# A change to a kernel

A Trainium2 kernel in raw Bass for eight cores. Each change is traced through the code before it is run; then its result is given, and at the end why.

## The inputs

From the reference program:

~~~python
D_MODEL = 1024
BATCH = 32
SEQ = 256
DEPTH = 2
DEC_BATCH = 2
DEC_SEQ = 2048
PAST_LEN = 512
GRID_W = 64
N_MIXERS = 2
N_HEADS = 16
HEAD_DIM = D_MODEL // N_HEADS
N_FOURIER_GROUPS = 4
FOURIER_GROUP = D_MODEL // N_FOURIER_GROUPS
WIN_ROWS_MAX = 8
WIN_COLS = 16
D_FF = -(-8 * D_MODEL // (3 * 256)) * 256
N_FOURIER_LAYERS = (DEPTH + N_MIXERS - 1) // N_MIXERS
N_NA_LAYERS = DEPTH // N_MIXERS
N_NORMS = 4
EPS = 1e-6
Q_BLOCK = 128
NEG_INF = -1e30
def setup_inputs(seed: int = 0) -> dict:
    key = jax.random.key(seed)
    ks = jax.random.split(key, 16)
    f32 = jnp.float32
    n = lambda k, shape, s: (jax.random.normal(k, shape, f32) * s)
    return {
        "x_prompt": n(ks[0], (BATCH, SEQ, D_MODEL), 1.0),
        "x_sample": n(ks[1], (DEC_BATCH, DEC_SEQ, D_MODEL), 1.0),
        "c": n(ks[2], (DEC_BATCH, D_MODEL), 1.0),
        "cache_k": n(ks[3], (DEC_BATCH, N_NA_LAYERS, PAST_LEN, N_HEADS, HEAD_DIM), 1.0),
        "cache_v": n(ks[4], (DEC_BATCH, N_NA_LAYERS, PAST_LEN, N_HEADS, HEAD_DIM), 1.0),
        "c_ctx": n(ks[5], (D_MODEL,), 1.0),
        "ada_w": n(ks[6], (DEPTH, D_MODEL, 6 * D_MODEL), 0.5 * D_MODEL ** -0.5),
        "ada_b": n(ks[7], (DEPTH, 6 * D_MODEL), 0.02),
        "norm_g": 1.0 + n(ks[8], (DEPTH, N_NORMS, D_MODEL), 0.01),
        "fourier_w_out": n(ks[9], (N_FOURIER_LAYERS, D_MODEL, D_MODEL), D_MODEL ** -0.5),
        "na_w_qkv": n(ks[10], (N_NA_LAYERS, D_MODEL, 3 * D_MODEL), D_MODEL ** -0.5),
        "na_rpb": n(ks[11], (N_NA_LAYERS, N_HEADS, 2 * WIN_ROWS_MAX - 1, 2 * WIN_COLS - 1), 0.1),
        "na_w_out": n(ks[12], (N_NA_LAYERS, D_MODEL, D_MODEL), D_MODEL ** -0.5),
        "ffn_w_gate": n(ks[13], (DEPTH, D_MODEL, D_FF), D_MODEL ** -0.5),
        "ffn_w_up": n(ks[14], (DEPTH, D_MODEL, D_FF), D_MODEL ** -0.5),
        "ffn_w_down": n(ks[15], (DEPTH, D_FF, D_MODEL), D_FF ** -0.5),
    }
~~~

## The kernel

This version passes the check below. Parts that the changes do not touch are left out, as marked.

~~~python
import numpy as np
import ml_dtypes
from contextlib import ExitStack
from itertools import chain
import concourse.bass as bass
import concourse.mybir as mybir
from concourse.bass_utils import run_bass_kernel_spmd
F32 = mybir.dt.float32
BF16 = mybir.dt.bfloat16
AF = mybir.ActivationFunctionType
ALU = mybir.AluOpType
D = 1024
# ... lines 13 to 27 left out
    def up(self, key, by=1):
        assert key not in self.seen, (self.name, key)
        self.seen.add(key)
        self.n += by
        self.at[key] = self.n
        return self.sem, by
    def of(self, key):
        if self.counting:
            return self.sem, self.at.get(key, 1)
        return self.sem, self.at[key]
# ... lines 38 to 51 left out
    def tile(self, name):
        return self.tiles[self.number(name)]
    def ended(self, name, sig, key):
        self.end[self.idx.get(name, 0)] = (sig, key)
# ... lines 56 to 64 left out
def emit(nc, T, counting):
# ... lines 66 to 95 left out
    with ExitStack() as st_:
        banks = [st_.enter_context(nc.psum_tensor("ps%d" % i, [128, 512], F32))[:, :] for i in range(8)]
# ... lines 98 to 106 left out
        def ring(name, tiles):
            r = T.setdefault(("ring", name), Ring(len(tiles)))
            r.begin(tiles)
            return r
        MM, SQ, HT, QT, KT, SG, MSB = (sig[n] for n in ("mm", "sq", "hT", "qT", "kT", "sg", "msb"))
        LNV, RSTD, EVA, EVD, PROD, TN, XUP = (sig[n] for n in ("lnv", "rstd", "evA", "evD", "prod", "tn", "xup"))
        BIAS, DVEC, CAS, BBF, FDC, DCF = (sig[n] for n in ("bias", "dvec", "ca", "bbf", "fdc", "dcfix"))
        PT, LNR, REC, OO, STG = (sig[n] for n in ("pT", "lnr", "rec", "oO", "stg"))
        XN, XSQ, XLN, XRS, XAB, XUV, XU, XSC = (sig[n] for n in ("xn", "xsq", "xln", "xrs", "xab", "xuv", "xu", "xsc"))
        CST, SCT, SGD, KTS = sig["cst"], sig["sct"], sig["sgd"], sig["kTs"]
        L_C, L_G, L_B, L_S, L_F, L_XO, L_XH, L_DX, L_BMC, OUT = (
            sig[n] for n in ("l_c", "l_g", "l_b", "l_s", "l_f", "l_xo", "l_xh", "l_dx", "l_bmc", "out"))
        L_XP = [sig["l_xp%d" % i] for i in range(8)]
        L_D = [sig["l_d%d" % i] for i in range(4)]
        ones = sb("ones", 0, (128,))
        dft256 = sb("dft256", 256, (3, 2, 256))
        bmc = sb("bmc", 256, (512,))
        cT = sb("cT", 3328, (8, 2), F32)
        scT = sb("scT", 3392, (8, 2))
        adaB = sb("adaB", 3424, (2, 48), F32)
        gT = sb("gT", 3808, (8, 8), F32)
        scal = sb("scal", 4064, (8,), F32)
        modT = sb("modT", 4096, (4, 48), F32)
        dv = sb("dv", 4864, (4, 32), F32)
        bbf = sb("bbf", 5376, (8,))
        fdc = sb("fdc", 5408, (8,), F32)
        xss = sb("xss", 5472, (24,), F32)
        xln = sb("xln", 5568, (24,), F32)
        xrs = sb("xrs", 5664, (24,), F32)
        xsc = sb("xsc", 5760, (4, 4), F32)
        ident = sb("ident", 5824, (128,))
        O_XP, O_XSO, O_XSH, O_W8, O_WD, O_RS = 6144, 38912, 55296, 64512, 80896, 92160
        O_TN, O_SG, O_SQ, O_A, O_B, O_SA, O_SB, O_ACT = 96256, 102400, 106496, 108544, 124928, 141312, 157696, 166912
        eps_v = scal[:, 2:3]
        Xp = sb("Xp", O_XP, (8, 1024), F32)
        Xso = sb("Xso", O_XSO, (8, 512), F32)
        Xsh = sb("Xsh", O_XSH, (8, 288), F32)
        msb_t = {("p", 0): sb("msb_p0", O_A, (8, 512), F32), ("p", 1): sb("msb_p1", O_B, (8, 512), F32),
                 ("s", 0): sb("msb_s0", O_SA, (8, 512), F32), ("s", 1): sb("msb_s1", O_SB, (8, 288), F32)}
        hT_t = {("p", 0): sb("hT_p0", O_A, (8, 512)), ("p", 1): sb("hT_p1", O_B, (8, 512)),
                ("s", 0): sb("hT_s0", O_SA, (8, 512)), ("s", 1): sb("hT_s1", O_SB, (8, 288))}
        act_t = {"p.0": sb("act_p0", O_ACT, (NFC, 1024)), "s.0": sb("act_s0", O_ACT, (NFC, 800)),
                 "p.1": sb("act_p1", O_ACT, (NFC, 1024)), "s.1": sb("act_s1", O_ACT, (NFC, 512))}
        w8 = ring("w8", [sb("w8_%d" % i, O_W8 + 4096 * i, (2, 8, 128)) for i in range(4)])
        wd = ring("wd", [sb("wd_%d" % i, O_WD + 5632 * i, (NFC, 128)) for i in range(2)])
        wx = ring("wx", [sb("wx%d" % i, O_SB + 4096 * i, (2, 8, 128)) for i in range(2)] +
                  [sb("wx%d" % (2 + i), O_XSH + 4096 * i, (2, 8, 128)) for i in range(2)])
        wdx = ring("wdx", [sb("wdx%d" % i, O_ACT + 22528 + 5632 * i, (NFC, 128)) for i in range(4)])
        rst = ring("rst", [sb("rst%d" % i, O_RS + 2048 * i, (512,), F32) for i in range(2)])
        tn = ring("tn", [sb("tn%d" % i, O_TN + 2048 * i, (512,), F32) for i in range(3)])
        sg = ring("sg", [sb("sg%d" % i, O_SG + 2048 * i, (512,), F32) for i in range(2)])
        sq = ring("sq", [sb("sq%d" % i, O_SQ + 1024 * i, (512,)) for i in range(2)])
        psum = ring("psum", banks[0:4])
        sc = ring("sc", banks[4:6])
        ot = ring("ot", banks[6:7])
        st = ring("st", banks[7:8])
        AB_p = sb("AB_p", O_ACT, (4, 8, 512))
        AB_s = sb("AB_s", O_SA, (16, 800))
        fT_p = [sb("fT_p0", O_ACT + 32768, (8, 512)), sb("fT_p1", O_WD, (8, 512))]
        fT_s = sb("fT_s", O_ACT, (8, 800))
        CA_s = sb("CA_s", O_ACT + 29184, (16, 256))
        U_lo = sb("U_lo", O_XSO, (12, 1024))
        U_hi = sb("U_hi", O_ACT + 8192, (4, 1024))
        stage_at = [O_SA, O_SA + 4096, O_SA + 8192, O_SA + 12288, O_A + 8192, O_A + 12288, O_B + 8192, O_B + 12288,
                    O_SB, O_SB + 4096, O_TN, O_RS, O_SA, O_SA + 4096, O_SA + 8192, O_SA + 12288]
        stage = [sb("stage%d" % i, o, (1024,), F32) for i, o in enumerate(stage_at)]
        fold = sb("fold", O_ACT + 40960, (1024,), F32)
        spare = sb("spare", O_TN + 4096, (1024,))
        dfts = [sb("dfts%d" % i, O_ACT + 16384 + 3200 * i, (4, 400)) for i in range(4)]
        dftx = sb("dftx", O_SG, (4, 400))
        qT_p = sb("qT_p", O_ACT, (8, 1024))
        V_p = sb("V_p", O_ACT + 16384, (8, 1024))
        kT_p = [sb("kT_p0", O_A + 8192, (8, 512)), sb("kT_p1", O_B + 8192, (8, 512))]
        pt_p = ring("pt_p", [sb("pT_p%d" % i, O_ACT + 32768 + 2048 * i, (2, 512)) for i in range(2)])
        stg = ring("stg", [sb("stg%d" % i, (O_ACT + 36864 + 2048 * i) if i < 4 else O_SG + 2048, (512,), F32) for i in range(5)])
        rec_p = ring("rec_p", [sb("rec_p%d" % i, O_SG + 1024 * i, (256,), F32) for i in range(2)])
        qT_s = sb("qT_s", O_XSH, (8, 512))
        kT_s = [sb("kT_s0", O_SA + 8192, (8, 512)), sb("kT_s1", O_SB + 4608, (8, 288))]
        V_s = sb("V_s", O_ACT + 30720, (7, 1024))
        bm = ring("bm", [sb("bm0", O_SA, (3, 512)), sb("bm1", O_SA + 3072, (3, 512)),
                         sb("bm2", O_SB, (3, 512)), sb("bm3", O_B + 12288, (3, 512))])
        ck = ring("ck", [sb("ck0", O_SA + 6144, (512,)), sb("ck1", O_SA + 7168, (512,))])
        cv = ring("cv", [sb("cv0", O_SB + 3072, (4, 128)), sb("cv1", O_XSH + 8192, (4, 128))])
        pt_s = ring("pt_s", [sb("pT_s%d" % i, O_A + 8192 + 2048 * i, (2, 512)) for i in range(4)] +
                    [sb("pT_s%d" % (4 + i), O_B + 8192 + 2048 * i, (2, 512)) for i in range(2)])
        pt_c = sb("pT_c", O_B + 15360, (2, 8, 32))
        rec_s = ring("rec_s", [sb("rec_s%d" % i, O_RS + 2048 * i, (512,), F32) for i in range(2)])
        COND = {"p": 0, "s": 1}
        LAYER = {"f": 0, "0": 0, "a": 1, "1": 1}
        WID = {"p": (512, 512), "s": (512, 288)}
        OFF = (0, 512)
        PREV = {"0": "f", "a": "0", "1": "a", "e": "1"}
        def blks_of(stg_):
            return (0,) if stg_ in ("s.1", "s.e") else (0, 1)
        def outs_of(stg_):
            return (0,) if stg_ in ("s.a", "s.1") else (0, 1)
        def before(stage_):
            return stage_[0] + "." + PREV[stage_[2]]
        def X(g, c, blk):
            if g == "p":
                return Xp[:, c, blk * 512:(blk + 1) * 512]
            return Xsh[:, c] if blk else Xso[:, c]
        def width(g, blk):
            return WID[g][blk]
        def cols(g, blk):
            return slice(OFF[blk], OFF[blk] + WID[g][blk])
        def dvv(l, cd, kind):
            return dv[:, l * 2 + cd, kind * 8:(kind + 1) * 8]
        def mod(l, cd, a, b):
            return modT[:, l * 2 + cd, a:b]
        def gate_vec(stage_):
            l = LAYER[stage_[2]]
            return dvv(l, COND[stage_[0]], 1 if stage_[2] in "fa" else 3)
        def pre_vecs(stage_):
            l, cd = LAYER[stage_[2]], COND[stage_[0]]
            if stage_[2] in "fa":
                return dvv(l, cd, 0), mod(l, cd, 0, 8)
            return dvv(l, cd, 2), mod(l, cd, 24, 32)
        def pre_ring(nxt, blk):
            if nxt == "p.f":
                return ot if blk else st
            return sc if nxt == "s.1" else st
        def post_ring(blk):
            return ot if blk else st
        def landed(r, pre, name):
            return sig["%s_%d" % (pre, r.number(name))].of(name)
        def mod_units(l, part):
            return [(l, part, j) for j in MODJ]
        def u_tile(P, kind, q):
            i = (P * 2 + kind) * 4 + q
            return U_lo[:, i] if i < 12 else U_hi[:, i - 12]
        def norm_steps(nxt, two):
            return 31 if two else 22
        def local_parts(u):
            if u == 4:
                return ((0, 0, 0, 0, 256), (0, 384, 256, 256, 512))
            if u == 5:
                return ((0, 128, 0, 0, 384), (1, 0, 384, -1, -1))
            return ((0, 256, 0, 128, 512), (1, 128, 384, 384, 512))
        def halo_cols(ap):
            return ap.rearrange("p (r c) -> p r c", c=32)[:, :, 24:32]
        def corner_cols(ap):
            return ap.rearrange("p (r c) -> p r c", c=32)[:, 12:16, 24:32]
        def up_ring(stg_, fc):
# ... lines 251 to 256 stand in the diff
        def sparse(gen, k):
            for _ in gen:
                for _ in range(k):
                    yield
        MODS1 = mod_units(1, 0) + mod_units(1, 1)
        QUARTERS = (("c", 0), ("c", 1), ("t", 0), ("c", 2), ("t", 1), ("c", 3), ("t", 2), ("t", 3))
        def at_groups(gen, where, count):
            def step():
                if count[0] in where:
                    next(gen, None)
                count[0] += 1
            return step
        ACT_FOLD = (16, 19, 22, 25, 28, 31, 40, 43, 46, 52, 54, 56)
        DVE_FOLD = (24, 28, 32, 36, 40, 44) + tuple(range(48, 58))
        def start_steps(ml0, np0):
            count = [0]
            def step():
                if count[0] % 2 == 0:
                    next(ml0, None)
                if count[0] >= 4:
                    next(np0, None)
                count[0] += 1
            return step
        def qkv_step(nb, at, vb, share):
            def step():
                next(nb, None)
                if vb:
                    for _ in range(share):
                        next(at, None)
            return step
        def key_step(at):
            count = [0]
            def step():
                for _ in range(2 - count[0] % 2):
                    next(at, None)
                count[0] += 1
            return step
        def pe_program(pe):
            def open_in(r, name):
                b = r.take(name)
                ev = r.before(name)
                if ev:
                    pe.wait_ge(*ev)
                return b
            def mods(units):
                for n0 in units:
                    n = ("mod",) + n0
                    wt = w8.take(n)
                    b = open_in(sc, n)
# ... lines 306 to 315 left out
            def post_stat(stg_, c, blk):
                x = (stg_, "post", blk)
                w = width(stg_[0], blk)
                b = open_in(post_ring(blk), x) if c == 0 else post_ring(blk).tile(x)
# ... lines 320 to 323 left out
            def pre_stat(stg_, c, blk):
                x = (stg_, "pre", blk)
                w = width(stg_[0], blk)
                r = pre_ring(stg_, blk)
                b = open_in(r, x) if c == 0 else r.tile(x)
# ... lines 329 to 345 left out
            def ffn_up(stg_, step):
# ... lines 347 to 349 left out
                def group(fc, wt, half, blk):
                    n = ("gu"[half], stg_, fc, blk)
                    b = open_in(psum, n)
# ... lines 353 to 379 left out
            def ffn_down(stg_, step):
# ... lines 381 to 383 left out
                for dc in range(8):
                    nd = ("dw", stg_, dc)
                    r, pre = down_ring(stg_, dc)
                    wt = r.take(nd)
                    for blk in blks:
                        n = ("m", stg_, dc, blk)
                        b = open_in(psum, n)
                        w = width(g, blk)
                        pe.wait_ge(*landed(r, pre, nd))
# ... lines 393 to 403 left out
            def project(stg_, src, waits, step):
                prior = None
                for jp in range(4):
                    n8 = ("pw", stg_, jp)
                    wt = w8.take(n8)
                    for a in range(2):
                        oc = 2 * jp + a
                        for blk in outs_of(stg_):
                            n = ("m", stg_, oc, blk)
                            b = open_in(psum, n)
# ... lines 414 to 431 left out
            def over_channels(q, step):
                for tc in range(8):
                    n = ("cd", q, tc)
                    b = open_in(psum, n)
# ... lines 436 to 443 left out
            def over_tokens(q, step):
                pe.wait_ge(*EVA.of(("cd", q, 6)))
                pe.wait_ge(*EVD.of(("cd", q, 7)))
                for lh in range(2):
                    for blk in range(2):
                        n = ("dft", "p", 2 * q + lh, blk)
                        b = open_in(psum, n)
# ... lines 451 to 458 left out
            def dft_s(step):
                pe.wait_ge(*L_DX.of("dftx"))
                for P in range(2):
                    for t in range(2):
# ... lines 463 to 467 left out
                        for dc in range(8):
                            n = ("dft", "s", P, t, dc)
                            b = open_in(psum, n)
# ... lines 471 to 476 left out
            def channel(step):
                n = ("fdc", "s")
                b = open_in(psum, n)
# ... lines 480 to 489 left out
                for blk in range(2):
                    w = width("s", blk)
                    for oc in range(8):
                        q, lh = oc // 2, oc % 2
                        n = ("ch", blk, oc)
                        b = open_in(psum, n)
# ... lines 496 to 508 left out
            def heads(stg_, jp, fresh, step):
# ... lines 510 to 512 left out
                for a in range(2):
                    oc = 2 * jp + a
                    for blk in ((0, 1) if oc >= 8 else outs_of(stg_)):
                        n = ("qk", stg_, oc, blk)
                        b = open_in(psum, n)
                        w = width(g, blk)
                        pe.wait_ge(*landed(w8, "w8", n8))
                        for ic in range(8):
                            if blk in fresh:
                                pe.wait_ge(*HT.of((stg_, blk, ic)))
                            m = pe.matmul(b[:, 0:w], lhsT=wt[:, a, ic], rhs=hT_t[g, blk][:, ic], start=ic == 0, stop=ic == 7)
                        fresh.discard(blk)
                        m.then_inc(*MM.up(n))
                        step()
                w8.ended(n8, MM, n)
            def values(stg_, vb, step):
                g = stg_[0]
                n8 = ("vw", stg_, vb)
                wt = w8.take(n8).rearrange("p a b c -> p (a b c)").rearrange("p (d n) -> p d n", d=8)
                for tc in range(8 if g == "p" else 7):
                    n = ("v", stg_, vb, tc)
                    b = open_in(psum, n)
                    blk, o = tc // 4, (tc % 4) * 128
                    rows = min(128, width(g, blk) - o)
                    pe.wait_ge(*landed(w8, "w8", n8))
                    for dc in range(8):
                        m = pe.matmul(b[0:rows, 0:256], lhsT=hT_t[g, blk][:, dc, o:o + rows], rhs=wt[:, dc],
                                      start=dc == 0, stop=dc == 7)
                    m.then_inc(*MM.up(n))
                    step()
                w8.ended(n8, MM, n)
            def attend_p():
                def scores(x):
                    _, seq, hp = x
                    blk, so = seq // 2, (seq % 2) * 256
                    pe.wait_ge(*KT.of(("p.a", hp, blk)))
                    pe.wait_ge(*QT.of(("p.a", hp, blk)))
                    b0 = open_in(sc, x + (0,))
                    b1 = open_in(sc, x + (1,))
                    for kc in range(2):
                        for h, b in ((0, b0), (1, b1)):
                            po = h * 64
                            m = pe.matmul(b[:, kc * 256:(kc + 1) * 256],
                                          lhsT=kT_p[blk][po:po + 64, hp, so + kc * 128:so + (kc + 1) * 128],
                                          rhs=qT_p[po:po + 64, hp, seq * 256:(seq + 1) * 256], start=True, stop=True)
# ... lines 558 to 564 stand in the diff
                    for h in range(2):
                        pe.wait_ge(*PT.of(x + (h,)))
                    for kc in range(2):
                        for h in range(2):
                            po = h * 64
                            pe.matmul(b[po:po + 64, 0:256], lhsT=V_p[:, seq * 2 + kc, hp * 128 + po:hp * 128 + po + 64],
                                      rhs=pT[:, h, kc * 256:(kc + 1) * 256], start=kc == 0, stop=False, skip_group_check=True)
                    for kc in range(2):
                        for h in range(2):
                            po = h * 64
                            m = pe.matmul(b[po:po + 64, 256:512], lhsT=ones[:, 0:64],
                                          rhs=pT[:, h, kc * 256:(kc + 1) * 256], start=False, stop=kc == 1,
                                          skip_group_check=True)
                    m.then_inc(*MM.up(("pv",) + x))
                    pt_p.ended(x, MM, ("pv",) + x)
                prior = None
                for vb in range(4):
                    for seq in range(4):
                        for hp in (2 * vb, 2 * vb + 1):
                            scores(("p", seq, hp))
                            if prior:
                                weigh(prior)
                            prior = ("p", seq, hp)
                            yield
                            yield
                            yield
                weigh(prior)
                yield
            def attend_s():
                pe.wait_ge(*CST.of("ident"))
                pe.wait_ge(*L_BMC.of("bmc"))
                pe.wait_ge(*KTS.of((7, 1)))
                pe.wait_ge(*QT.of(("s.a", 7, 0)))
                for h in range(2):
                    po = h * 64
                    b = open_in(sc, ("cor", h))
                    pe.matmul(b[0:32, 0:256], lhsT=ident[0:32, 0:32], rhs=bmc[0:32, h * 256:(h + 1) * 256], start=True, stop=False,
                              skip_group_check=True)
                    for hp in range(8):
                        m = pe.matmul(b[0:32, hp * 32:(hp + 1) * 32], lhsT=kT_s[1][po:po + 64, hp, 256:288],
                                      rhs=corner_cols(qT_s[po:po + 64, hp]), start=False, stop=hp == 7, skip_group_check=True)
                    m.then_inc(*MM.up(("cor", h)))
                yield
                def scores(hp, u):
                    x = ("s", hp, u)
                    b = [open_in(sc, x + (0,)), open_in(sc, x + (1,))]
                    if u == 0:
                        pe.wait_ge(*landed(ck, "ck", hp))
                    if u < 4:
                        for h in range(2):
                            po = h * 64
                            m = pe.matmul(b[h], lhsT=ck.tile(hp)[po:po + 64, u * 128:(u + 1) * 128], rhs=qT_s[po:po + 64, hp],
                                          start=True, stop=True)
                        m.then_inc(*MM.up(("sc",) + x))
                        if u == 3:
                            ck.ended(hp, MM, ("sc",) + x)
                        return
                    for h in range(2):
                        if u == 4:
                            pe.wait_ge(*landed(bm, "bm", (hp, h)))
                        pe.matmul(b[h], lhsT=ident, rhs=bm.tile((hp, h))[:, u - 4], start=True, stop=False, skip_group_check=True)
                    for kt, ko, c0, q0, q1 in local_parts(u):
                        for h in range(2):
# ... lines 628 to 637 left out
                def weigh(hp, u):
                    x = ("s", hp, u)
                    pT = pt_s.tile(x)
                    if u == 0:
                        o = open_in(ot, ("s", hp))
                        d = open_in(st, ("s", hp))
# ... lines 644 to 647 left out
                    else:
                        o, d = ot.tile(("s", hp)), st.tile(("s", hp))
# ... lines 650 to 751 left out
            def out_p(blk):
                yield OO.of(("p", 3, 7))
            project("p.a", lambda ic, blk: qT_p[:, ic, cols("p", blk)], out_p, lambda: None)
# ... lines 755 to 763 left out
            def out_s(blk):
                yield OO.of(("s", 7, 1))
# ... lines 766 to 777 left out
        def act_program(act):
            def rstd_of(x):
# ... lines 780 to 785 left out
                if x[1] == "post":
# ... lines 787 to 791 left out
                act.activation(out=t, in_=r.tile(x)[:, 0:w], func=AF.Ln, bias=eps_v, scale=1.0 / D).then_inc(*LNV.up(x))
                r.ended(x, LNV, x)
                act.wait_ge(*LNV.of(x))
                act.activation(out=t, in_=t, func=AF.Exp, scale=-0.5).then_inc(*RSTD.up(x))
            def norm(nxt):
# ... lines 797 to 801 left out
                for blk in bl:
                    rstd_of((prev, "post", blk))
# ... lines 804 to 809 left out
                def square(blk, c):
                    x = (nxt, "pre", blk)
                    act.wait_ge(*XUP.of((prev, blk, c)))
                    act.activation(out=hT_t[g, blk][:, c], in_=X(g, c, blk), func=AF.Square).then_inc(*SQ.up(x + (c,)))
                def shift(blk, c):
                    x = (nxt, "pre", blk, c)
# ... lines 816 to 819 left out
                for k in range(1, (31 if two else 22)):
# ... lines 821 to 824 left out
                    if k == 12:
                        rstd_of((nxt, "pre", 0))
                    if k == 21 and two:
                        rstd_of((nxt, "pre", 1))
# ... lines 829 to 833 left out
            def evac_m(stg_, oc, blk):
                n = ("m", stg_, oc, blk)
                x = (stg_, "post", blk, oc)
# ... lines 837 to 885 left out
            def first_norm():
                bvec = pre_vecs("p.f")[1]
                for c in range(8):
                    act.wait_ge(*L_XP[c].of(c))
                    for blk in range(2):
                        act.activation(out=hT_t["p", blk][:, c], in_=X("p", c, blk), func=AF.Square).then_inc(
                            *SQ.up(("p.f", "pre", blk, c)))
                for blk in range(2):
                    rstd_of(("p.f", "pre", blk))
                for c in range(8):
                    for blk in range(2):
                        x = ("p.f", "pre", blk, c)
# ... lines 898 to 901 left out
            def prep_s():
                for q in range(4):
# ... lines 904 to 912 left out
                    act.activation(out=xln[:, i:i + 4], in_=xss[:, i:i + 4], func=AF.Ln, bias=eps_v, scale=1.0 / D).then_inc(
# ... lines 914 to 956 left out
                            act.activation(out=fT_s[:, oc, cols("s", blk)], in_=psum.tile(n)[:, 0:width("s", blk)],
                                           func=AF.Copy).then_inc(*EVA.up(n))
                            if blk == 1:
                                psum.ended(n, EVA, n)
                        step()
            def heads(stg_, jp, step):
                g = stg_[0]
                for a in range(2):
                    oc = 2 * jp + a
                    for blk in ((0, 1) if oc >= 8 else outs_of(stg_)):
                        n = ("qk", stg_, oc, blk)
                        w = width(g, blk)
                        if oc < 8:
                            act.wait_ge(*MM.of(n))
                            q = qT_p[:, oc, cols(g, blk)] if g == "p" else qT_s[:, oc]
                            act.activation(out=q, in_=psum.tile(n)[:, 0:w], func=AF.Identity, scale=0.125).then_inc(
                                *QT.up((stg_, oc, blk)))
                            psum.ended(n, QT, (stg_, oc, blk))
                        elif g == "p":
                            act.wait_ge(*MM.of(n))
                            act.activation(out=kT_p[blk][:, oc - 8], in_=psum.tile(n), func=AF.Copy).then_inc(
                                *KT.up((stg_, oc - 8, blk)))
                        step()
            def values(stg_, vb, step):
                g = stg_[0]
                for tc in range(8 if g == "p" else 7):
                    n = ("v", stg_, vb, tc)
                    if g == "p" and tc % 2 == 0:
                        act.wait_ge(*MM.of(n))
                        act.activation(out=V_p[:, tc, 256 * vb:256 * vb + 256], in_=psum.tile(n)[:, 0:256],
                                       func=AF.Copy).then_inc(*EVA.up(n))
                    if g == "s" and tc < 5:
                        if vb == 0 and tc == 0:
                            for t2 in (3, 4, 5, 6, 7):
                                nv = ("v", "p.a", 3, t2)
                                act.wait_ge(*sig["so_%d" % stg.number(nv)].of(nv))
                        act.wait_ge(*MM.of(n))
                        act.activation(out=V_s[:, tc, 256 * vb:256 * vb + 256], in_=psum.tile(n)[:, 0:256],
                                       func=AF.Copy).then_inc(*EVA.up(n))
                        psum.ended(n, EVA, n)
                    step()
            def attend_p():
                def recip(x):
                    t = rec_p.take(x)
                    ev = rec_p.before(x)
# ... lines 1002 to 1008 stand in the diff
                for vb in range(4):
                    for seq in range(4):
                        for hp in (2 * vb, 2 * vb + 1):
                            x = ("p", seq, hp)
                            t = pt_p.take(x)
                            ev = pt_p.before(x)
                            if ev:
                                act.wait_ge(*ev)
                            act.wait_ge(*MM.of(("sc",) + x))
                            for h in range(2):
                                act.activation(out=t[:, h], in_=sc.tile(x + (h,)), func=AF.Exp).then_inc(*PT.up(x + (h,)))
                                sc.ended(x + (h,), PT, x + (h,))
                            yield
                            if prior:
                                recip(prior)
                            yield
                            yield
                            prior = x
                yield
                recip(prior)
            def attend_s():
                act.wait_ge(*XUP.of(("p.a", 1, 7)))
                for h in range(2):
                    act.wait_ge(*MM.of(("cor", h)))
                    act.activation(out=pt_c[0:32, h], in_=sc.tile(("cor", h))[0:32, 0:256].rearrange("p (a b) -> p a b", a=8),
                                   func=AF.Exp).then_inc(*PT.up(("cor", h)))
                    sc.ended(("cor", h), PT, ("cor", h))
                yield
                for hp in range(8):
                    for u in range(7):
                        x = ("s", hp, u)
                        t = pt_s.take(x)
                        ev = pt_s.before(x)
                        if ev:
                            act.wait_ge(*ev)
                        act.wait_ge(*MM.of(("sc",) + x))
                        for h in range(2):
                            act.activation(out=t[:, h], in_=sc.tile(x + (h,)), func=AF.Exp).then_inc(*PT.up(x + (h,)))
                            sc.ended(x + (h,), PT, x + (h,))
                        yield
                for _ in range(3):
                    yield
            act.wait_ge(*L_C.of("c"))
            act.activation(out=scT, in_=cT, func=AF.Silu).then_inc(*SCT.up("scT"))
            act.wait_ge(*L_S.of("scal"))
# ... lines 1054 to 1113 left out
            act.activation(out=xln[:, 0:1], in_=xss[:, 0:1], func=AF.Ln, bias=eps_v, scale=1.0 / D).then_inc(*XLN.up("table"))
# ... lines 1115 to 1117 left out
        def dve_program(dve):
# ... lines 1119 to 1147 left out
            def norm(nxt):
# ... lines 1149 to 1158 left out
                def tail(blk, c):
                    x = (prev, "post", blk)
# ... lines 1161 to 1176 left out
                def scale(blk, c):
                    x = (nxt, "pre", blk)
# ... lines 1179 to 1245 left out
            def first_norm(m00):
# ... lines 1247 to 1250 left out
                for c in range(8):
                    for blk in range(2):
                        x = ("p.f", "pre", blk)
# ... lines 1254 to 1264 left out
            def prep_s():
                for q in range(4):
# ... lines 1267 to 1274 left out
                    for k, src, term, plus in ((1, c, a, fold), (3, d, b, c)):
# ... lines 1276 to 1278 left out
                        elif q > 0:
# ... lines 1280 to 1359 left out
            def heads(stg_, jp, step):
                g = stg_[0]
                for a in range(2):
                    oc = 2 * jp + a
                    for blk in ((0, 1) if oc >= 8 else outs_of(stg_)):
                        n = ("qk", stg_, oc, blk)
                        if oc >= 8 and g == "p":
                            t = stg.take(n)
                            ev = stg.before(n)
                            if ev:
                                dve.wait_ge(*ev)
                            dve.wait_ge(*KT.of((stg_, oc - 8, blk)))
                            dve.tensor_copy(out=t, in_=psum.tile(n)).then_inc(*STG.up(n))
                            psum.ended(n, STG, n)
                        elif oc >= 8:
                            dve.wait_ge(*MM.of(n))
                            dve.tensor_copy(out=kT_s[blk][:, oc - 8], in_=psum.tile(n)[:, 0:width(g, blk)]).then_inc(
                                *KTS.up((oc - 8, blk)))
                            psum.ended(n, KTS, (oc - 8, blk))
                        step()
            def values(stg_, vb, step):
                g = stg_[0]
                for tc in range(8 if g == "p" else 7):
                    n = ("v", stg_, vb, tc)
                    if g == "p":
                        if tc % 2:
                            dve.wait_ge(*MM.of(n))
                            dve.tensor_copy(out=V_p[:, tc, 256 * vb:256 * vb + 256], in_=psum.tile(n)[:, 0:256]).then_inc(*EVD.up(n))
                        t = stg.take(n)
                        ev = stg.before(n)
                        if ev:
                            dve.wait_ge(*ev)
                        if tc % 2 == 0:
                            dve.wait_ge(*EVA.of(n))
                        dve.tensor_copy(out=t[:, 0:256], in_=psum.tile(n)[:, 0:256]).then_inc(*STG.up(n))
                        psum.ended(n, STG, n)
                    elif tc >= 5:
                        if vb == 0 and tc == 5:
                            for t2 in (3, 4, 5, 6, 7):
                                nv = ("v", "p.a", 3, t2)
                                dve.wait_ge(*sig["so_%d" % stg.number(nv)].of(nv))
                        rows = 32 if tc == 6 else 128
                        dve.wait_ge(*MM.of(n))
                        dve.tensor_copy(out=V_s[0:rows, tc, 256 * vb:256 * vb + 256], in_=psum.tile(n)[0:rows, 0:256]).then_inc(
                            *EVD.up(n))
                        psum.ended(n, EVD, n)
                    step()
            def attend_p():
# ... lines 1408 to 1416 stand in the diff
                    for seq in range(4):
                        for hp in (2 * vb, 2 * vb + 1):
                            yield
                            if prior:
                                finish(prior)
                            yield
                            yield
                            prior = ("p", seq, hp)
                yield
                finish(prior)
            def attend_s():
                yield
                def recip(hp, half):
                    n = ("s", hp, half)
                    if half == 0:
                        rec_s.take(("s", hp))
                        dve.wait_ge(*MM.of(("pv", "s", hp, 6)))
                    h = slice(256 * half, 256 * half + 256)
                    dve.reciprocal(out=rec_s.tile(("s", hp))[:, h], in_=st.tile(("s", hp))[:, h]).then_inc(*REC.up(n))
                def finish(hp):
                    for half in range(2):
                        n = ("s", hp, half)
                        h = slice(256 * half, 256 * half + 256)
                        dve.wait_ge(*REC.of(n))
                        dve.tensor_tensor(out=qT_s[:, hp, h], in0=ot.tile(("s", hp))[:, h], in1=rec_s.tile(("s", hp))[:, h],
                                          op=ALU.mult).then_inc(*OO.up(n))
                    ot.ended(("s", hp), OO, ("s", hp, 1))
                    st.ended(("s", hp), OO, ("s", hp, 1))
                for hp in range(8):
                    for u in range(7):
                        if hp > 0 and u in (0, 1):
                            recip(hp - 1, u)
                        if hp > 0 and u == 2:
                            finish(hp - 1)
                        yield
                for u in range(2):
                    recip(7, u)
                    yield
                finish(7)
                yield
            m00 = mods(mod_units(0, 0))
            first_norm(m00)
            ps = prep_s()
            step = at_groups(ps, DVE_FOLD, [0])
            for i, (kind, q) in enumerate(QUARTERS):
                if kind == "c":
# ... lines 1463 to 1539 left out
        def pool_program(pool):
# ... lines 1541 to 1562 left out
            def load_down(stg_, dc):
                name = ("dw", stg_, dc)
                r, pre = down_ring(stg_, dc)
# ... lines 1566 to 1568 left out
                pool.dma_start(out=r.tile(name), in_=dW[LAYER[stg_[2]] * 8 + dc].rearrange("p (a b) -> p a b", a=NFC)).then_inc(
                    *sig["%s_%d" % (pre, r.number(name))].up(name, 16))
# ... lines 1571 to 1575 left out
            def last_up(lo, hi):
                for fc in range(lo, hi):
# ... lines 1578 to 1580 left out
                    r, pre = up_ring("s.1", fc)
# ... lines 1582 to 1584 left out
                    pool.dma_start(out=r.tile(name), in_=guW[NFC + fc].rearrange("p (a b c) -> p a b c", a=2, b=8)).then_inc(
                        *sig["%s_%d" % (pre, r.number(name))].up(name, 16))
# ... lines 1587 to 1678 left out
                pass
            pool.wait_ge(*MM.of(("m", "p.1", 7, 1)))
            for dc in range(4):
                load_down("s.1", dc)
                for _ in last_up(14 + 2 * dc, 16 + 2 * dc):
                    pass
            for dc in range(4, 8):
                load_down("s.1", dc)
        def sp_program(sp):
            sp.dma_start(out=cT, in_=cT_in.rearrange("p (a b) -> p a b", a=8)).then_inc(*L_C.up("c", 16))
            sp.dma_start(out=scal, in_=scal_in).then_inc(*L_S.up("scal", 16))
            for c in range(8):
                sp.dma_start(out=Xp[:, c], in_=xT_in["p"][:, c * 1024:(c + 1) * 1024]).then_inc(*L_XP[c].up(c, 16))
                if c == 1:
                    sp.dma_start(out=adaB, in_=adaB_in.rearrange("p (a b) -> p a b", a=2)).then_inc(*L_B.up("adaB", 16))
                    sp.dma_start(out=gT, in_=gT_in.rearrange("p (a b) -> p a b", a=8)).then_inc(*L_G.up("gT", 16))
            for q in range(4):
                if q == 2:
                    sp.wait_ge(*HT.of(("p.f", 1, 7)))
                if q == 3:
                    sp.dma_start(out=dftx[0:1], in_=dftx_in.rearrange("p (a b) -> p a b", a=4)).then_inc(*L_DX.up("dftx", 16))
                    sp.wait_ge(*MM.of(("dft", "p", 7, 1)))
                    for i in range(2):
                        sp.dma_start(out=dfts[i], in_=dfts_in[i].rearrange("p (a b) -> p a b", a=4)).then_inc(*L_D[i].up(i, 16))
                    sp.wait_ge(*XU.of((0, 1, 1)))
                for k in range(4):
                    sp.dma_start(out=stage[4 * q + k], in_=xtok_in[:, (4 * q + k) * 1024:(4 * q + k + 1) * 1024]).then_inc(
                        *sig["stage_%d" % (4 * q + k)].up((q, k), 16))
            for i in range(2, 4):
                sp.dma_start(out=dfts[i], in_=dfts_in[i].rearrange("p (a b) -> p a b", a=4)).then_inc(*L_D[i].up(i, 16))
            sp.wait_ge(*MM.of(("dft", "s", 1, 1, 7)))
            sp.dma_start(out=Xso, in_=xT_in["so"].rearrange("p (a b) -> p a b", a=8)).then_inc(*L_XO.up("x", 16))
            sp.dma_start(out=Xsh, in_=xT_in["sh"].rearrange("p (a b) -> p a b", a=8)).then_inc(*L_XH.up("x", 16))
            for vb in range(4):
                for oc in (8 + 2 * vb, 9 + 2 * vb):
                    for blk in range(2):
                        n = ("qk", "p.a", oc, blk)
                        hp = oc - 8
                        sp.wait_ge(*STG.of(n))
                        sp.dma_start(out=kT_out[:, hp * 1024 + blk * 512:hp * 1024 + (blk + 1) * 512], in_=stg.tile(n)).then_inc(
                            *sig["so_%d" % stg.number(n)].up(n, 16))
                        stg.ended(n, sig["so_%d" % stg.number(n)], n)
                for tc in range(8):
                    n = ("v", "p.a", vb, tc)
                    sp.wait_ge(*STG.of(n))
# ... lines 1724 to 1729 stand in the diff
                sp.dma_start(out=yT_out["p"][:, c * 1024:(c + 1) * 1024], in_=Xp[:, c]).then_inc(*OUT.up(("p", c), 16))
            for c in range(8):
                sp.wait_ge(*XUP.of(("s.1", 0, c)))
                sp.dma_start(out=yT_out["s"][:, c * 512:(c + 1) * 512], in_=Xso[:, c]).then_inc(*OUT.up(("s", c), 16))
            sp.wait_ge(*OUT.of(("s", 7)))
            for tc in (3, 4, 5, 6, 7):
                n = ("v", "p.a", 3, tc)
                sp.wait_ge(*sig["so_%d" % stg.number(n)].of(n))
        with nc.Block() as block:
            @block.tensor
            def _(pe):
                pe_program(pe)
            @block.scalar
            def _(act):
                act_program(act)
            @block.vector
            def _(dve):
                dve_program(dve)
            @block.gpsimd
            def _(pool):
                pool_program(pool)
            @block.sync
            def _(sp):
                sp_program(sp)
def build_program():
    T = {}
    for _ in range(2):
        emit(bass.Bass("TRN2", target_bir_lowering=False), T, True)
    nc = bass.Bass("TRN2", target_bir_lowering=False)
    emit(nc, T, False)
    return nc
def _fm(a):
    t = a.shape[0]
    return np.ascontiguousarray(a.T.reshape(8, 128, t).transpose(1, 0, 2).reshape(128, 8 * t))
def _w8(w):
    n = w.shape[1]
    x = w.reshape(8, 128, n // 256, 2, 128)
    return np.ascontiguousarray(x.transpose(2, 1, 3, 0, 4).reshape(n // 256, 128, 2048))
def _consts():
    s = np.arange(256)
    ang = 2.0 * np.pi * ((s[:, None] * s[None, :]) % 256) / 256.0
    c256, s256 = np.cos(ang), np.sin(ang)
    def lay(m):
        return m.reshape(2, 128, 256).transpose(1, 0, 2)
    dft256 = np.stack([lay(c256), lay(s256), lay(-s256)], axis=1).reshape(128, 1536).astype(np.float32)
# ... lines 1775 to 1906 left out
~~~

## The check

Each version is built for the chip and then run in the instruction-level simulator with its race detector on. The run must end, and the outputs must be finite and agree with the reference within bounds. A version can fail by a data race, a semaphore race, a deadlock, NaN or inf, wrong values, a read of memory that it has not written, or a refusal by the build. The simulator fills memory that was never written with NaN and refuses most reads of bytes that still belong to an earlier tile.

## Change 1, to the kernel above

~~~diff
--- before.py
+++ after.py
@@ -251,6 +251,10 @@
             return (wx, "wx") if stg_ == "s.1" and fc % 2 else (w8, "w8")
         def down_ring(stg_, dc):
             return (wdx, "wdx") if stg_ == "s.1" and 2 <= dc < 6 else (wd, "wd")
+        UNITS_P = [("p", seq, hp) for vb in range(4) for seq in range(4) for hp in (2 * vb, 2 * vb + 1)]
+        def bank_p(x):
+            i = UNITS_P.index(x)
+            return banks[7] if i >= 7 and i % 2 else banks[6]
         def nothing(n):
             for _ in range(n):
                 yield
@@ -558,7 +562,14 @@
                     m.then_inc(*MM.up(("sc",) + x))
                 def weigh(x):
                     _, seq, hp = x
-                    b = open_in(ot, x)
+                    b = bank_p(x)
+                    i = UNITS_P.index(x)
+                    if i == 0:
+                        pe.wait_ge(*LNV.of(("s.0", "post", 1)))
+                    elif i == 7:
+                        pe.wait_ge(*LNV.of(("s.a", "pre", 1)))
+                    else:
+                        pe.wait_ge(*OO.of(UNITS_P[i - 1 if i < 7 else i - 2]))
                     pT = pt_p.tile(x)
                     pe.wait_ge(*EVA.of(("v", "p.a", hp // 2, seq * 2)))
                     pe.wait_ge(*EVD.of(("v", "p.a", hp // 2, seq * 2 + 1)))
@@ -1002,7 +1013,7 @@
                     if ev:
                         act.wait_ge(*ev)
                     act.wait_ge(*MM.of(("pv",) + x))
-                    act.activation(out=t, in_=ot.tile(x)[:, 256:512], func=AF.Ln).then_inc(*LNR.up(x))
+                    act.activation(out=t, in_=bank_p(x)[:, 256:512], func=AF.Ln).then_inc(*LNR.up(x))
                     act.wait_ge(*LNR.of(x))
                     act.activation(out=t, in_=t, func=AF.Exp, scale=-1.0).then_inc(*REC.up(x))
                 prior = None
@@ -1408,9 +1419,8 @@
                 def finish(x):
                     _, seq, hp = x
                     dve.wait_ge(*REC.of(x))
-                    dve.tensor_tensor(out=qT_p[:, hp, seq * 256:(seq + 1) * 256], in0=ot.tile(x)[:, 0:256], in1=rec_p.tile(x),
+                    dve.tensor_tensor(out=qT_p[:, hp, seq * 256:(seq + 1) * 256], in0=bank_p(x)[:, 0:256], in1=rec_p.tile(x),
                                       op=ALU.mult).then_inc(*OO.up(x))
-                    ot.ended(x, OO, x)
                     rec_p.ended(x, OO, x)
                 prior = None
                 for vb in range(4):
@@ -1724,6 +1734,7 @@
                     sp.dma_start(out=v_out[:, tc * 1024 + vb * 256:tc * 1024 + (vb + 1) * 256], in_=stg.tile(n)[:, 0:256]).then_inc(
                         *sig["so_%d" % stg.number(n)].up(n, 16))
                     stg.ended(n, sig["so_%d" % stg.number(n)], n)
+            sp.wait_ge(*MM.of(("u", "s.1", 19, 0)))
             for c in range(8):
                 for blk in range(2):
                     sp.wait_ge(*XUP.of(("p.1", blk, c)))
~~~

### Trace

1. The diff, hunk by hunk.
   - Hunk 1 adds `UNITS_P` (32 tuples) and `bank_p`: bank 7 for odd i >= 7, else bank 6.
   - Hunk 2 (PE `weigh`) replaces `open_in(ot, x)` with `bank_p(x)` and a hand-picked wait on LNV or OO.
   - Hunk 3 (ACT `recip`) moves the Ln input from `ot.tile(x)` to `bank_p(x)[:, 256:512]`.
   - Hunk 4 (DVE `finish`) moves `in0` to `bank_p(x)[:, 0:256]` and drops `ot.ended`.
   - Hunk 5 (SP) adds `sp.wait_ge(*MM.of(("u", "s.1", 19, 0)))` before the output DMAs.

2. Names and order of hunk 1. `UNITS_P` runs vb, seq, hp in the same order as all three `attend_p` loops, and each x is the tuple `("p", seq, hp)`, so `index` always finds it. First trips: i=0 is ("p",0,0), i=1 is ("p",0,1), i=7 is ("p",3,1), i=8 is ("p",0,2). Last: i=31 is ("p",3,7). Banks: 0 to 6 on bank 6, 7 on bank 7, 8 on bank 6, 9 on bank 7, 31 on bank 7. `banks[i]` is a [128, 512] F32 view, the same object the rings `ot` (`banks[6:7]`) and `st` (`banks[7:8]`) hold. The slices 0:256 and 256:512 stay inside one 2 KiB bank.

3. Reuse between units. Does each unit wait for the previous owner of its own bank? For i=1..6 the wait is `OO.of(UNITS_P[i - 1])`, on bank 6 as required. For i=8 it is OO of unit 6, the last on bank 6; unit 7 went to bank 7. For i=9 it is OO of unit 7, for i=10 unit 8, for i=31 unit 29. All match. Does OO cover both readers? DVE's multiply waits `REC.of(x)`, which follows LNR, whose Ln is the ACT read; the multiply is the DVE read and carries OO. Both reads are thus finished when OO arrives, so the next start=True meets no reader.

4. Bank 6 at i=0. The ring would have handed over the previous `ot` tile's end. `post_ring(1)` is `ot`, and `rstd_of` ends a statistic tile with LNV. The stage before s.a is s.0, and `outs_of("s.0")` is (0, 1), so ("s.0","post",1) exists and `norm("s.a")` issues its rstd at its start. LNV is raised by ACT only, so an earlier post statistic on bank 6 also lies below that count. Pre statistics use `ot` only for p.f. Unit 0 is properly ordered.

5. Bank 7 at i=7. It holds the s.a pre statistics, because `pre_ring("s.a", blk)` is `st`. The wait is on `LNV.of(("s.a","pre",1))`, the last Ln read there; key and block exist since `outs_of("s.0")` is (0, 1). LNV of pre 0 and of the post statistics precedes it in ACT's queue. The Trainium skill's PSUM page says two engines on one bank and quadrant at once raise a collision; here the semaphore separates the ACT read from the PE write.

6. Can the wait at i=7 deadlock? It needs PE's s.a pre statistics for block 1 issued before `weigh` of unit 7. `qkv_step` advances `nb` every step but `at` only when vb is nonzero. A vb pass has 4 query, 4 key and 8 value steps, 16 in all, so `nb` has made 16 steps when attention begins. `weigh` of unit 7 falls inside the trip of unit 8, after 24 yields, on the 25th advance. With share 1 that is at or beyond `nb` step 31; with share 2 it is the 13th step of vb=1, `nb` step 29. ACT's rstd of pre block 1 is at k == 21. The share values are in left-out lines, but a vb holds only 8 units of 3 yields against 16 steps, so a share above 2 would outrun its V tiles. PE's statistic calls sit in left-out lines; they feed the Ln at 21, so they belong near that step. Margin is about 8 steps, and ACT needs nothing later from PE to reach k 21.

7. Steady-state progress. In trip k PE issues `scores(k)` and `weigh(k-1)`, which waits for OO of unit k-3 (or k-2 for early units). DVE's `finish(k-2)` comes in its trip k-1 and needs REC of k-2, which ACT issues after the exponentials of k-1, whose scores PE has already issued before `weigh(k-2)`. No cycle forms. `rec_p` has two slots and still ends with OO.

8. What lost its wait when `ot.ended(x, OO, x)` went? The next `ot` and `st` tiles now see statistic tiles as predecessors: ("p.a","post",1) on bank 6 after ("s.0","post",1), and ("p.a","post",0) on bank 7 after ("s.a","pre",1). Could the post statistics overwrite units 30 and 31 before their reads? `out_p` yields `OO.of(("p", 3, 7))`, the OO of unit 31, for `project("p.a")`. DVE raises OO in order, so every unit's reads are over when the projection's matmuls begin. The post statistics need squares of the projection's output, hence come later. The body of `project` is left out, but the projection reads `qT_p`, which `finish` writes, so that wait is needed there anyway.

9. The other user, `attend_s`, opens `ot` and `st` as ("s", hp). Its ACT part starts with `act.wait_ge(*XUP.of(("p.a", 1, 7)))`, which follows the p.a norm, hence the projection. The PV matmuls need the exponentials, so they cannot reach banks 6 and 7 earlier.

10. Accumulation inside the bank. In `weigh` the kc=0 matmuls with start=True cover partitions 0-63 and 64-127; each clears its own quadrants of the bank. Columns 256:512 then use start=False on clear bits and overwrite, as the skill's rule on `has_written` states. Statistics left in bank 7 therefore do not leak into unit 7's sums.

11. SP's added wait. The key has the form `("gu"[half], stg_, fc, blk)`; D_FF is 2816, so with 128 columns per tile there are 22 of them, 19 is in range, and `outs_of("s.1")` is (0,). The MM increment of `group` is in left-out lines. Does s.1 need anything from SP after this point? The DMAs behind it only write y_out from `Xp` and `Xso`; OUT is waited on at the end of SP. The printed weight buffers, `w8` at O_W8, `wd` at O_WD, `wx` at O_SB and O_XSH and `wdx` in O_ACT, do not overlap `Xp`, nor `Xso` (38912 to 55296). The wait only delays output, and `XUP` waits remain per column.

12. Weighing. No printed line gives a race, stale read or cycle. The riskiest new access is unit 7's write to bank 7, closed by `pe.wait_ge(*LNV.of(("s.a", "pre", 1)))`; the lost ring handover is closed by `yield OO.of(("p", 3, 7))`. The residual doubt is the hidden interleaving. The forecast is a pass.

Verdict before the run: it passes the check (chance of passing: 86 in 100).

### Result

The version passed the check. It also gave the right result on a Trainium2 chip.

## Why change 1 passed

A near version deadlocked:

~~~text
DeadlockException: Deadlock detected!
simulate(): machine quiescent with 5 timeline(s) still parked — deadlock:
  Core 0: ACT waits for PE, PE waits for ACT.
  Core 0: ACT is stuck at I-10806 (EventSemaphore, just before kernel.py:1021): s_mm (Sem100) is 475 and must be >= 476. PE I-4918 (Matmult, kernel.py:556) would add 1, but comes 8 instructions after I-4910, where PE is stuck; 508 more instructions would add to it.
  Core 0: PE is stuck at I-4910 (EventSemaphore, just after kernel.py:331): s_lnv (Sem109) is 17 and must be >= 18. ACT I-10850 (Activation, kernel.py:794) would add 1, but comes 44 instructions after I-10806, where ACT is stuck; 9 more instructions would add to it.
[cut]
~~~

From that version to this one (the hunks that bear on the fault; 3 others are left out):

~~~diff
--- before.py
+++ after.py
@@ -253,4 +252,8 @@
         def down_ring(stg_, dc):
             return (wdx, "wdx") if stg_ == "s.1" and 2 <= dc < 6 else (wd, "wd")
+        UNITS_P = [("p", seq, hp) for vb in range(4) for seq in range(4) for hp in (2 * vb, 2 * vb + 1)]
+        def bank_p(x):
+            i = UNITS_P.index(x)
+            return banks[7] if i >= 7 and i % 2 else banks[6]
         def nothing(n):
             for _ in range(n):
@@ -560,5 +563,12 @@
                 def weigh(x):
                     _, seq, hp = x
-                    b = open_in(otp, x)
+                    b = bank_p(x)
+                    i = UNITS_P.index(x)
+                    if i == 0:
+                        pe.wait_ge(*LNV.of(("s.0", "post", 1)))
+                    elif i == 7:
+                        pe.wait_ge(*LNV.of(("s.a", "pre", 1)))
+                    else:
+                        pe.wait_ge(*OO.of(UNITS_P[i - 1 if i < 7 else i - 2]))
                     pT = pt_p.tile(x)
                     pe.wait_ge(*EVA.of(("v", "p.a", hp // 2, seq * 2)))
@@ -579,5 +589,4 @@
                     m.then_inc(*MM.up(("pv",) + x))
                     pt_p.ended(x, MM, ("pv",) + x)
-                pe.wait_ge(*LNV.of(("s.a", "pre", 1)))
                 prior = None
                 for vb in range(4):
~~~

The likeliest break was bank 7, which holds the s.a pre statistics until ACT's Ln of block 1 has read them. The change puts the first attention unit there at i=7 and guards it with `elif i == 7: pe.wait_ge(*LNV.of(("s.a", "pre", 1)))`.

The near version took its banks from a ring, by `open_in(otp, x)`, whose definition is not printed, and waited for the same LNV before `prior = None`, ahead of the first `scores`. The run shows the cycle: PE at I-4910 needs s_lnv 18 and has 17. ACT at I-10806 needs s_mm 476 and has 475, from PE I-4918. Eight instructions fit the KT wait, the QT wait, two `open_in` waits and four matmuls of one `scores` call. The near version's wait precedes every `scores`, so the pair is unit 0's scores and the pre-1 Ln. That Ln, I-10850, stands 44 instructions further on in ACT's program.

By `qkv_step` the first advance of attention is about norm step 17, and ACT reaches `if k == 21 and two:` only later. ACT waits inside attention for a score that PE withholds until that step. Units 0 to 6 on bank 6 let scores and exponentials proceed, and ACT passes k 21 before PE's first bank 7 wait.

The deciding rule comes from the code and message: a wait must not stand ahead of work that its producer needs first.

The trace in hindsight. The forecast was right, and by the true cause: step 6 decided it, by asking whether ACT reaches k 21 before PE waits at i=7. Its count of 24 yields and the 25th advance holds.



Step 6 rests on left-out lines for the share values and PE's statistic calls, and its bound on the share is a guess. Steps 8 and 11 lean on the left-out bodies of `project` and `group`. The result settles these doubts for the simulator and for the chip run reported: no cycle formed, and bank 7 was handed over correctly. The near version's run supports step 6, since a wait before unit 0 falls at about step 17, ahead of 21.

To carry over. When a hand-placed wait replaces a ring's handover in interleaved per-engine generators, count where the producing engine issues the awaited increment, and check that nothing it must pass first depends on work placed behind the wait.
